# A change to a kernel

A Trainium2 kernel in raw Bass. Each change is traced through the code before it is run; then its result is given, and at the end why.

## The inputs

From the reference program:

~~~python
D_MODEL = 2048
BATCH = 1
SEQ = 256
DEPTH = 2
HEAD_DIM = 128
N_HEADS = D_MODEL // HEAD_DIM
N_HEADS_A = N_HEADS // 2
N_HEADS_B = N_HEADS - N_HEADS_A
N_HEADS_C = N_HEADS
DILATED_CONFIGS = ((128, 1), (512, 4), (2048, 16))
MOBA_BLOCK = 256
MOBA_TOPK = 3
MOBA_Q_CHUNK = 16
FOX_Q_BLOCK = 128
FORGET_BIAS_MEAN = 2.0
ROT_DIM = HEAD_DIM // 4
ROPE_THETA = 500000.0
MEM_TOKENS = 256
MEM_HEADS = 4
MEM_HEAD_DIM = 128
D_FF = ((8 * D_MODEL // 3 + 255) // 256) * 256
CONV_WIDTH = 3
RMS_EPS = 1e-6
N_EVEN = (DEPTH + 1) // 2
N_ODD = DEPTH // 2
kernel_name = "hybrid_dilated_moba_fox_trunk"
_drawn_inputs = setup_inputs
def setup_inputs(seed: int = 0) -> dict:
    key = jax.random.key(seed)
    ks = jax.random.split(key, 24)
    f32 = jnp.float32
    def nrm(k, shape, fan_in):
        return jax.random.normal(k, shape, f32) * (fan_in ** -0.5)
    def gain(k, shape):
        return 1.0 + 0.02 * jax.random.normal(k, shape, f32)
    w_ab = (N_HEADS_A + N_HEADS_B) * HEAD_DIM
    w_c = N_HEADS_C * HEAD_DIM
    w_m = MEM_HEADS * MEM_HEAD_DIM
    x = jax.random.normal(ks[0], (BATCH, SEQ, D_MODEL), f32)
    mem = jax.random.normal(ks[1], (BATCH, MEM_TOKENS, D_MODEL), f32)
    positions = (jax.random.randint(ks[2], (BATCH, 1), 0, 1024, dtype=jnp.int32)
                 + jnp.arange(SEQ, dtype=jnp.int32)[None, :])
    return {
        "x": x,
        "mem": mem,
        "positions": positions,
        "w_in_ab": nrm(ks[3], (N_EVEN, D_MODEL, 3 * w_ab), D_MODEL),
        "w_out_ab": nrm(ks[4], (N_EVEN, w_ab, D_MODEL), w_ab),
        "w_in_c": nrm(ks[5], (N_ODD, D_MODEL, 3 * w_c + N_HEADS_C), D_MODEL),
        "b_f": FORGET_BIAS_MEAN + 0.5 * jax.random.normal(ks[6], (N_ODD, N_HEADS_C), f32),
        "w_out_c": nrm(ks[7], (N_ODD, w_c, D_MODEL), w_c),
        "g_mix_pre": gain(ks[8], (DEPTH, D_MODEL)),
        "g_mix_post": gain(ks[9], (DEPTH, D_MODEL)),
        "g_mem_kv": gain(ks[10], (DEPTH, D_MODEL)),
        "g_mem_pre": gain(ks[11], (DEPTH, D_MODEL)),
        "g_mem_post": gain(ks[12], (DEPTH, D_MODEL)),
        "w_mq": nrm(ks[13], (DEPTH, D_MODEL, w_m), D_MODEL),
        "w_mk": nrm(ks[14], (DEPTH, D_MODEL, w_m), D_MODEL),
        "w_mv": nrm(ks[15], (DEPTH, D_MODEL, w_m), D_MODEL),
        "w_mo": nrm(ks[16], (DEPTH, w_m, D_MODEL), w_m),
        "g_ffn_pre": gain(ks[17], (DEPTH, D_MODEL)),
        "g_ffn_post": gain(ks[18], (DEPTH, D_MODEL)),
        "w_up": nrm(ks[19], (DEPTH, D_MODEL, 2 * D_FF), D_MODEL),
        "conv_w": nrm(ks[20], (DEPTH, CONV_WIDTH, 2 * D_FF), CONV_WIDTH),
        "conv_b": 0.02 * jax.random.normal(ks[21], (DEPTH, 2 * D_FF), f32),
        "w_down": nrm(ks[22], (DEPTH, D_FF, D_MODEL), D_FF),
    }
def setup_inputs(seed=0):
    import zlib
    import numpy as np
    out = dict(_drawn_inputs(seed))
    spreads = {}
    factors = {'g_mix_post': 2.809,
     'g_mem_pre': 3.643,
     'g_mem_post': 3.461,
     'g_ffn_pre': 3.033,
     'g_ffn_post': 4.301,
     'conv_b': 3.005}
    for name, (base, spread) in spreads.items():
        noise = np.random.default_rng([zlib.crc32(name.encode()), seed]).standard_normal(out[name].shape)
        drawn = base * np.exp(spread * noise) if base else spread * noise
        out[name] = __import__('jax').numpy.asarray(drawn.astype(out[name].dtype))
    for name, factor in factors.items():
        out[name] = (out[name] * factor).astype(out[name].dtype)
    return out
~~~

## The kernel

This version passes the check below. Parts that the changes do not touch are left out, as marked.

~~~python
from contextlib import ExitStack
import numpy as np
import concourse.bass as bass
from concourse import mybir
F32 = mybir.dt.float32
F32R = mybir.dt.float32r
I32 = mybir.dt.int32
ALU = mybir.AluOpType
ACT = mybir.ActivationFunctionType
AX = mybir.AxisListType
P = 128
D = 2048
SEQ = 256
HALF = 2
KT = D // P
# ... lines 16 to 22 left out
SLAB_KT = 2
RING = 4
# ... lines 25 to 27 left out
GS = KT // SLAB_KT
# ... lines 29 to 50 left out
def build(nc, x, mem, positions, w_in_ab, w_out_ab, w_in_c, b_f, w_out_c,
# ... lines 52 to 56 left out
    with ctx:
# ... lines 58 to 69 left out
        raw = place("raw", [P, RING, SLAB_KT, N])
        w_hi = place("w_hi", [P, RING, SLAB_KT, N], F32R)
        w_lo = place("w_lo", [P, RING, SLAB_KT, N], F32R)
        a_at = cursor[0]
        a_hi = place("a_hi", [P, KT, SEQ], F32R)
        a_lo = place("a_lo", [P, KT, SEQ], F32R)
# ... lines 76 to 85 left out
        KB = 1024
        qkT = place("qkT", [P, 2 * HEADS, SEQ], at=big_at)
        v_sb = place("v_sb", [P, HALF, D], at=big_at + 32 * KB)
        m_hi = place("m_hi", [P, KT, SEQ], F32R, at=big_at + 48 * KB)
        m_lo = place("m_lo", [P, KT, SEQ], F32R, at=big_at + 64 * KB)
# ... lines 91 to 110 left out
        wf_raw = place("wf_raw", [P, KT, HEADS], at=y_at)
        wf_hi = place("wf_hi", [P, KT, HEADS], F32R, at=y_at + 1 * KB)
        wf_lo = place("wf_lo", [P, KT, HEADS], F32R, at=y_at + 2 * KB)
# ... lines 114 to 122 left out
        gT = place("gT", [P, len(GAINS), LAYERS, KT])
# ... lines 124 to 138 left out
        raw_landed = [sem(f"raw_landed_{i}") for i in range(RING)]
# ... lines 140 to 145 left out
        PER_LAYER = dict(
# ... lines 147 to 151 left out
            mem_landed=64, mem_t=8, m_hi=16, m_lo=16, mem_sq=8, mc=4, m_rstd=1, m_ev_a=3, m_ev_d=3, mqk_t=2,
# ... lines 153 to 161 left out
        NORM_STEPS = KT // SLAB_KT
# ... lines 163 to 194 left out
        def pair_heads(q):
            return (2 * q, 2 * q + 1) if 0 <= q < HEADS // 2 else ()
# ... lines 197 to 200 left out
        def _(sp):
            def slab(n, s, src):
                if not (isinstance(n, int) and n < RING):
                    sp.wait_ge(lo_ready, n - (RING - 1))
                sp.dma_start(raw[:, s], src.rearrange("(j p) n -> p j n", p=P)).then_inc(raw_landed[s], 16)
            def groups(n0, w, cols, slabs):
                for g, c0 in enumerate(cols):
                    for s in range(slabs):
                        n = n0 + g * slabs + s
                        slab(n, n % RING, w[s * SLAB_KT * P:(s + 1) * SLAB_KT * P, c0:c0 + N])
            def groups_loop(n0, w, count, col0, stride, slabs, pair=1):
                with sp.Fori(0, count) as i:
                    for g in range(pair):
                        for s in range(slabs):
                            k = g * slabs + s
                            slab(i * (pair * slabs) + (n0 + k), k % RING,
                                 w[s * SLAB_KT * P:(s + 1) * SLAB_KT * P, bass.ds(i * stride + (col0 + g * N), N)])
            sp.dma_start(ident[:], identity).then_inc(small_landed, 16)
            for a, g in enumerate((g_mix_pre, g_mem_kv, g_mem_pre, g_ffn_pre)):
                sp.dma_start(gain_in[a * LAYERS * KT:(a + 1) * LAYERS * KT, :],
                             g.rearrange("l (t p) -> (l t) p", p=P)).then_inc(small_landed, 16)
            w_ins, w_outs = (w_in_ab[0], w_in_c[0]), (w_out_ab[0], w_out_c[0])
            for L in range(LAYERS):
# ... lines 224 to 226 left out
                for s in range(GS):
# ... lines 228 to 231 left out
                    slab(qkv + s, (qkv + s) % RING, w_in[s * SLAB_KT * P:(s + 1) * SLAB_KT * P, 0:N])
# ... lines 233 to 267 left out
                with sp.Fori(0, FF_GROUPS) as i:
                    for g in range(2):
                        for s in range(GS):
                            k = g * GS + s
                            slab(i * (2 * GS) + (n0 + PHASE["up"] + k), k % RING,
# ... lines 273 to 282 left out
        def _(act):
            def split(n, s):
                act.wait_ge(raw_landed[s], landed(n, s))
                if not (isinstance(n, int) and n < RING):
                    act.wait_ge(slab_used, n - (RING - 1))
                act.activation(w_hi[:, s], raw[:, s], ACT.Copy).then_inc(hi_ready, 1)
            def landed(n, s):
                if isinstance(n, int):
                    return 16 * (n // RING + 1)
                return (n - s) * (16 // RING) + 16
            def ahead(n, s=None):
                if isinstance(n, int) and n + AHEAD >= TOTAL_SLABS:
                    return
                split(n + AHEAD, (n + AHEAD) % RING if s is None else (s + AHEAD) % RING)
# ... lines 297 to 321 left out
            def start(sub, n):
                split(n + 2, (n + 2) % RING)
                norm_hi(sub, 2)
                split(n + 3, (n + 3) % RING)
                for i in range(LEAD, 2 * LEAD + 1):
                    norm_hi(sub, i)
                for s in range(2, GS):
                    split(n + s + 2, (n + s + 2) % RING)
# ... lines 330 to 342 left out
            def tail(sub, after, e):
                ahead(e - 4)
# ... lines 345 to 347 left out
                ahead(e - 3)
# ... lines 349 to 352 left out
                ahead(e - 2)
# ... lines 354 to 357 left out
                ahead(e - 1)
# ... lines 359 to 363 left out
            for L in range(LAYERS):
# ... lines 365 to 383 left out
                        .then_inc(LS(L, "qk_st_a"), 1)
                def qk_group(G, par, n):
                    for s in range(GS):
                        if s == 0:
                            qk_evac(G - 1, 1 - par)
                        if s == 4:
                            qk_store(G - 1)
                        ahead(n + s, s)
                if L == 0:
                    act.wait_ge(sem("angles"), 1)
                    act.activation(sin_t[:], ang[:, 4], ACT.Sin).then_inc(sem("tables"), 1)
                    act.activation(cos_t[:], ang[:, 5], ACT.Sin, bias=half_pi[:], scale=-1.0).then_inc(sem("tables"), 1)
                qk_group(1, 1, n + GS)
                with act.Fori(1, 4) as i:
                    for k in range(2):
                        qk_group(i * 2 + k, k, i * (2 * GS) + (n + k * GS))
                def v_evac(vg):
                    act.wait_ge(slab_used, n0 + PHASE["qkv"] + (9 + vg) * GS)
                    act.activation(v_sb[:, 0, vg * N:(vg + 1) * N], acc[:, vg % 2, 0, :], ACT.Copy,
                                   scale=stat(1, 0, 1)).then_inc(LS(L, "v_ev_a"), 1)
                def load_mem(c):
                    act.dma_start(mem_in[:], mem[0, :, c * N:(c + 1) * N].rearrange("(h p) n -> p h n", p=P))\
                        .then_inc(LS(L, "mem_landed"), 16)
                def mem_step(q):
                    if q == -4:
                        load_mem(0)
                    if not 0 <= q < 4 * D_GROUPS:
                        return
                    c, r = q // 4, q % 4
                    if r in (1, 2):
                        m = 2 * c + r - 1
                        act.wait_ge(*LV(L, "mem_t", m + 1))
                        for j in range(SLAB_KT):
                            kt = SLAB_KT * m + j
                            act.activation(m_hi[:, kt, :], tp[:, m % 2, j * SEQ:(j + 1) * SEQ], ACT.Copy,
                                           scale=gT[:, 1, L, kt:kt + 1]).then_inc(LS(L, "m_hi"), 1)
                    if r == 2:
                        for h in range(HALF):
                            square(mem_in[:, h, :], h, c, (0, 8), junk, LS(L, "mem_sq"))
                        if c + 1 < D_GROUPS:
                            act.wait_ge(*LV(L, "mem_sq", HALF * (c + 1)))
                            load_mem(c + 1)
                for vg in range(4):
                    for s in range(GS):
                        if s == 0:
                            if vg == 0:
                                qk_evac(7, 1)
                            else:
                                v_evac(vg - 1)
                        if s == 4 and vg == 0:
                            qk_store(7)
                        if L and vg == 1 and s == 2:
                            act.wait_ge(*LV(L, "tables_landed", 16 * 8))
                            act.activation(wf_hi[:], wf_raw[:], ACT.Copy).then_inc(LS(L, "wf_hi"), 1)
                        if L and vg == 2 and s == 4:
                            act.wait_ge(*LV(L, "fg", 3))
                            act.activation(fabs[:], fabs[:], ACT.Exp, scale=-1.0).then_inc(LS(L, "fe"), 1)
                            act.wait_ge(*LV(L, "fe", 1))
                            act.activation(fabs[:], fabs[:], ACT.Ln, bias=1.0).then_inc(LS(L, "fe"), 1)
                        mem_step((vg - 1) * GS + s)
                        ahead(n + (8 + vg) * GS + s)
                def o_hi(h):
                    act.wait_ge(*LV(L, "o_t", h + 1))
                    act.activation(a_hi[:, h, :], acc[:, 1, h % 2, 0:SEQ], ACT.Copy).then_inc(LS(L, "o_hi"), 1)
                def probs(h):
                    act.wait_ge(*LV(L, "row_max", h + 1))
                    o = 8 * (h % 4)
                    for t, (a, b) in enumerate(((0, W0), (W0, W0 + W1))):
                        act.activation(prob[:, h % 4, a:b], prob[:, h % 4, a:b], ACT.Exp,
                                       bias=stats[:, 2, o + 2 + t:o + 3 + t],
                                       accum_out=stats[:, 2, o + 4 + t:o + 5 + t]).then_inc(LS(L, "exp"), 1)
                def prob_store(h):
                    act.wait_ge(*LV(L, "p_t", h + 1))
                    if h >= 2:
# ... lines 458 to 464 stand in the diff
                def attend_last(q):
                    for h in pair_heads(q - 1):
                        prob_store(h)
                n = n0 + PHASE["mk"]
                for s in range(GS):
# ... lines 470 to 477 stand in the diff
                            y_square(sub, g - 1, h, n + g * slabs)
                    if 1 <= g < D_GROUPS - 1 and s == 1:
                        gain_chunk(sub, g + 1)
                def m_evac(n_done, par, dst, scale, done):
                    act.wait_ge(slab_used, n_done)
                    act.activation(dst[:, 0, :], acc[:, par, 0, :], ACT.Copy, scale=scale).then_inc(done, 1)
                def m_store(k, dst):
                    act.wait_ge(*LV(L, "mqk_t", k + 1))
                    act.activation(dst[:, 0:2, :], aux[:, 0, :].rearrange("p (a b) -> p a b", a=2), ACT.Copy)\
                        .then_inc(LS(L, "mqk_st_a"), 1)
                n = n0 + PHASE["out"]
                for g in range(D_GROUPS):
                    for s in range(GS):
                        y_group(mix, g, s, GS, n)
                        if g * GS + s >= D_GROUPS * GS - TAIL:
                            continue
                        if g == 0:
# ... lines 495 to 503 stand in the diff
                n = n0 + PHASE["mq"]
                tail(mix, mm, n)
                start(mm, n)
                def m_probs(h):
                    act.wait_ge(*LV(L, "m_max", h + 1))
                    for t in range(HALF):
                        act.activation(mprob[:, h, t * SEQ:(t + 1) * SEQ], tp[:, h % 2, t * SEQ:(t + 1) * SEQ],
                                       ACT.Exp, scale=SCALE, bias=stats[:, 2, 8 * h + 2 + t:8 * h + 3 + t],
                                       accum_out=stats[:, 2, 8 * h + 4 + t:8 * h + 5 + t])\
                            .then_inc(LS(L, "m_exp"), 1)
                def m_prob_store(h):
                    act.wait_ge(*LV(L, "mp_t", h + 1))
                    act.activation(mprobT[:, h, :], aux[:, h % 2, :], ACT.Copy).then_inc(LS(L, "mp_st"), 1)
                n = n0 + PHASE["mv"]
                for s in range(GS):
                    if s == 0:
                        act.wait_ge(*SV(mm, "rstd", 1))
                        m_evac(n, 0, mq_stage, stat(1, 0, 1), LS(L, "m_ev_a"))
                    if s == 1:
                        m_store(1, mqT)
                    if s >= 4:
                        m_prob_store(s - 4)
                    if 2 <= s < 2 + MEM_HEADS:
                        m_probs(s - 2)
                    ahead(n + s)
                act.wait_ge(*LV(L, "mv_half", 1))
                act.activation(mv_sb[:, 0, :], acc[:, 1, 0, :], ACT.Copy, scale=stat(1, 2, 3)).then_inc(LS(L, "m_ev_a"), 1)
                for h in range(MEM_HEADS):
                    act.wait_ge(*LV(L, "mo_t", h + 1))
                    act.activation(a_hi[:, h, :], m_out(h), ACT.Copy).then_inc(LS(L, "mo_hi"), 1)
                n = n0 + PHASE["mo"]
                for g in range(2):
                    for s in range(MEM_GS):
                        y_group(mm, g, s, MEM_GS, n)
                        if g * MEM_GS + s < D_GROUPS * MEM_GS - TAIL:
                            ahead(n + g * MEM_GS + s)
                n = n0 + PHASE["up"]
                tail(mm, ffn, n)
                start(ffn, n)
                def u_evac(k, G, dst, par):
                    act.wait_ge(slab_used, G * GS + (n0 + PHASE["up"] + GS))
                    if not (isinstance(G, int) and G < 2):
                        act.wait_ge(*LV(L, "u_t", G - 1))
                    act.activation(dst[:, 0, :], acc[:, par, 0, :], ACT.Copy, scale=stat(1, 0, 1))\
                        .then_inc(LS(L, "u_ev_a"), 1)
                def conv_tap(G, src, dst, par, i):
                    act.wait_ge(*LV(L, "u_t", G + 1))
                    if not (isinstance(i, int) and i == 0):
                        act.wait_ge(*LV(L, "hid_lo", i))
                    for j in range(4):
                        c = i * 4 + (j + par * FF_KT)
                        act.activation(dst[:, j, :], src[:, j // 2, (j % 2) * SEQ:(j % 2 + 1) * SEQ], ACT.Identity,
                                       scale=tap(CW - 1, c), bias=tap(CW, c)).then_inc(LS(L, "tap_a"), 1)
                def tap(t, c):
                    return convT[:, t, bass.ds(c, 1)]
                def silu(i):
                    act.wait_ge(*LV(L, "conv_done", i * 16 + 8))
                    act.activation(conv_gate[:], conv_gate[:], ACT.Silu).then_inc(LS(L, "silu"), 1)
                def hid_hi_part(i):
                    act.wait_ge(*LV(L, "prod", i + 1))
                    act.activation(hid_hi[:, bass.ds(i * 4, 4), :], conv_val[:], ACT.Copy).then_inc(LS(L, "hid_hi"), 1)
                def val_tail(i, q):
                    if q == 0:
                        u_evac(1, i * 2 + 1, u_val, 1)
                    if q == 3:
                        conv_tap(i * 2 + 1, aux, conv_val, 1, i)
                    if q == 5:
                        hid_hi_part(i)
                def up_pair(i, n, first):
                    for q in range(GS if first else 0, 2 * GS):
                        if not first:
                            val_tail(i - 1, q)
                        if q == GS:
# ... lines 577 to 583 left out
                        ahead(n + q, q)
# ... lines 585 to 588 left out
                for g in range(D_GROUPS):
                    for s in range(FF_GS):
# ... lines 591 to 593 left out
                        if g * FF_GS + s < D_GROUPS * FF_GS - TAIL:
                            ahead(n + g * FF_GS + s)
                tail(ffn, ("mix", L + 1) if L + 1 < LAYERS else None, n + D_GROUPS * FF_GS)
        @block.vector
        def _(dve):
# ... lines 599 to 601 left out
            def ahead(n, s=None):
                if isinstance(n, int) and n + AHEAD >= TOTAL_SLABS:
                    return
                split(n + AHEAD, (n + AHEAD) % RING if s is None else (s + AHEAD) % RING)
# ... lines 606 to 628 left out
            def start(sub, n):
                norm_add(sub, 3)
                norm_add(sub, 4)
                split(n + 2, (n + 2) % RING)
# ... lines 633 to 637 left out
                split(n + 3, (n + 3) % RING)
# ... lines 639 to 641 left out
                for s in range(2, GS):
                    if 2 * LEAD + s < ITEMS:
                        norm_add(sub, 2 * LEAD + s)
                    split(n + s + 2, (n + s + 2) % RING)
                    if 2 * LEAD + s - 1 < ITEMS:
                        norm_lo(sub, 2 * LEAD + s - 1)
            def tail(sub, after, e):
                ahead(e - 4)
# ... lines 650 to 652 left out
                ahead(e - 3)
# ... lines 654 to 659 left out
                ahead(e - 2)
# ... lines 661 to 664 left out
                ahead(e - 1)
# ... lines 666 to 674 left out
            for L in range(LAYERS):
# ... lines 676 to 736 left out
                def qk_group(G, par, n):
                    for s in range(GS):
# ... lines 739 to 742 left out
                        ahead(n + s, s)
# ... lines 744 to 751 left out
                def mem_step(q):
                    if 0 <= q < 4 * D_GROUPS and q % 4 in (1, 2):
                        m = 2 * (q // 4) + q % 4 - 1
                        dve.wait_ge(*LV(L, "m_hi", SLAB_KT * (m + 1)))
                        for j in range(SLAB_KT):
                            kt = SLAB_KT * m + j
                            dve.scalar_tensor_tensor(out=m_lo[:, kt, :], in0=tp[:, m % 2, j * SEQ:(j + 1) * SEQ],
                                                     scalar=gT[:, 1, L, kt:kt + 1], in1=m_hi[:, kt, :].bitcast(F32),
                                                     op0=ALU.mult, op1=ALU.subtract).then_inc(LS(L, "m_lo"), 1)
                for vg in range(4):
                    for s in range(GS):
                        if s == 0:
                            if vg == 0:
                                qk_evac(7, 1)
                            else:
                                v_evac(vg - 1)
                        if s == 4 and vg == 0:
                            qk_store(7)
                        if L and vg == 1 and s == 2:
                            dve.wait_ge(*LV(L, "wf_hi", 1))
                            dve.tensor_tensor(wf_lo[:], wf_raw[:], wf_hi[:].bitcast(F32), ALU.subtract)\
                                .then_inc(LS(L, "wf_lo"), 1)
                        if L and vg == 1 and s == 6:
                            fg = LS(L, "fg")
                            dve.wait_ge(*LV(L, "fg_mm", 1))
                            dve.tensor_copy(fabs[:], aux[0:HEADS, 1, 0:SEQ]).then_inc(LS(L, "fg_st"), 1)
                            dve.wait_ge(*LV(L, "fg_st", 1))
                            dve.tensor_tensor(fones[:], aux[0:HEADS, 0, 0:SEQ], fabs[:], ALU.mult).then_inc(LS(L, "fg_st"), 1)
                            dve.wait_ge(*LV(L, "fg_st", 2))
                            dve.tensor_scalar(fz[:], fones[:], bf_sb[:], None, ALU.add).then_inc(fg, 1)
                            dve.tensor_scalar(fneg[:], fones[:], bf_sb[:], 0.0, ALU.add, ALU.min).then_inc(fg, 1)
                            dve.wait_ge(fg, 2)
                            dve.scalar_tensor_tensor(out=fabs[:], in0=fneg[:], scalar=-2.0, in1=fz[:],
                                                     op0=ALU.mult, op1=ALU.add).then_inc(fg, 1)
                            dve.memset(fones[:], 1.0).then_inc(LS(L, "fg_st"), 1)
                            dve.memset(fb[:].bitcast(F32), 0.0).then_inc(LS(L, "fg_st"), 1)
                            dve.tensor_tensor(sel[:], ident[0:P // 2, 0:HEADS], ident[0:P // 2, 32:32 + HEADS], ALU.add)\
                                .then_inc(LS(L, "fg_st"), 1)
                        if L and vg == 3 and s == 1:
                            fg = LS(L, "fg")
                            dve.wait_ge(*LV(L, "fe", 2))
                            dve.tensor_tensor(fz[:], fabs[:], fneg[:], ALU.subtract).then_inc(fg, 1)
                            dve.wait_ge(fg, 4)
                            dve.wait_ge(*LV(L, "fg_st", 5))
                            dve.tensor_tensor_scan(fneg[:], fones[:], fz[:], 0.0, ALU.mult, ALU.add).then_inc(fg, 1)
                            dve.wait_ge(fg, 5)
                            dve.tensor_scalar(fbias[:], fneg[:], 1.0 / SCALE, None, ALU.mult).then_inc(fg, 1)
                            dve.wait_ge(fg, 6)
                            dve.tensor_copy(fb[0:HEADS, :], fbias[:]).then_inc(fg, 1)
                            dve.wait_ge(fg, 7)
                            dve.tensor_tensor(fb[32:32 + HEADS, :], fbias[:], fb[0:HEADS, :].bitcast(F32), ALU.subtract)\
                                .then_inc(LS(L, "fbias"), 1)
                        mem_step((vg - 1) * GS + s)
                        ahead(n + (8 + vg) * GS + s)
                def scores(h):
                    mask = 1 if (L == 0 and h < HEADS // 2) else 0
                    if h == 0:
                        dve.wait_ge(*LV(L, "tables_landed", 16 * (8 if L else 6)))
                    if h >= 4:
                        dve.wait_ge(*LV(L, "p_t", h - 3))
                    dve.wait_ge(*LV(L, "s", h + 1))
                    o = 8 * (h % 4)
                    for t, (a, b) in enumerate(((0, W0), (W0, W0 + W1))):
                        dve.tensor_tensor_reduce(prob[:, h % 4, a:b], tp[:, h % 2, a:b], masks[:, mask, a:b],
                                                 SCALE, 3.0 * MASKED, ALU.add, ALU.max,
                                                 stats[:, 2, o + t:o + t + 1]).then_inc(LS(L, "s_max"), 1)
                    dve.wait_ge(*LV(L, "s_max", 2 * (h + 1)))
                    dve.tensor_scalar(stats[:, 2, o + 2:o + 4], stats[:, 2, o:o + 2], -1.0, None, ALU.mult)\
                        .then_inc(LS(L, "row_max"), 1)
                def normalise(h):
                    o = 8 * (h % 4)
                    dve.wait_ge(*LV(L, "exp", 2 * (h + 1)))
                    dve.reciprocal(stats[:, 2, o + 6:o + 8], stats[:, 2, o + 4:o + 6]).then_inc(LS(L, "recip"), 1)
                    dve.wait_ge(*LV(L, "recip", h + 1))
                    for t, (a, b) in enumerate(((0, W0), (W0, W0 + W1))):
                        dve.tensor_scalar(prob[:, h % 4, a:b], prob[:, h % 4, a:b],
                                          stats[:, 2, o + 6 + t:o + 7 + t], None, ALU.mult)\
                            .then_inc(LS(L, "p"), 1)
                def o_lo(h):
                    dve.wait_ge(*LV(L, "o_hi", h + 1))
                    dve.tensor_tensor(a_lo[:, h, :], acc[:, 1, h % 2, 0:SEQ], a_hi[:, h, :].bitcast(F32),
                                      ALU.subtract).then_inc(LS(L, "o_lo"), 1)
# ... lines 834 to 840 stand in the diff
                        normalise(h)
                n = n0 + PHASE["mk"]
                for s in range(GS):
                    if s == 0:
                        v_evac(3)
                    attend_first(s)
                    ahead(n + s)
                    attend_last(s)
                def m_evac(n_done, par, dst, scale, done):
                    dve.wait_ge(slab_used, n_done)
                    dve.tensor_scalar(dst[:, 1, :], acc[:, par, 1, :], scale, None, ALU.mult).then_inc(done, 1)
                def m_store(k, dst):
                    dve.wait_ge(*LV(L, "mqk_t", k + 1))
                    dve.tensor_copy(dst[:, 2:4, :], aux[:, 1, :].rearrange("p (a b) -> p a b", a=2))\
                        .then_inc(LS(L, "mqk_st_d"), 1)
                n = n0 + PHASE["out"]
                for g in range(D_GROUPS):
                    for s in range(GS):
                        if g and s == 0:
                            for h in range(HALF):
                                y_gain(mix, g - 1, h)
                        if g * GS + s >= D_GROUPS * GS - TAIL:
                            continue
                        if g == 0:
                            if s == 0:
                                dve.wait_ge(*LV(L, "m_rstd", 1))
                                m_evac(n, 0, mk_stage, stat(1, 3, 4), LS(L, "m_ev_d"))
                            attend_first(GS + s)
                            if s == 4:
                                m_store(0, mkT)
                            if s == 6:
                                dve.wait_ge(*LV(L, "conv_t", 1))
                                dve.tensor_copy(convT[:], tp[:, 0, 0:(CW + 1) * FF_TILES]
                                                .rearrange("p (t c) -> p t c", t=CW + 1)).then_inc(LS(L, "conv_st"), 1)
                        ahead(n + g * GS + s)
                n = n0 + PHASE["mq"]
                tail(mix, mm, n)
                start(mm, n)
                def m_scores(h):
                    dve.wait_ge(*LV(L, "ms", h + 1))
                    o = 8 * h
                    dve.tensor_reduce(stats[:, 2, o:o + 2], tp[:, h % 2, :].rearrange("p (t k) -> p t k", t=HALF),
                                      AX.X, ALU.max).then_inc(LS(L, "ms_max"), 1)
                    dve.wait_ge(*LV(L, "ms_max", h + 1))
                    dve.tensor_scalar(stats[:, 2, o + 2:o + 4], stats[:, 2, o:o + 2], -SCALE, None, ALU.mult)\
                        .then_inc(LS(L, "m_max"), 1)
                def m_normalise(h):
                    o = 8 * h
                    dve.wait_ge(*LV(L, "m_exp", 2 * (h + 1)))
                    dve.reciprocal(stats[:, 2, o + 6:o + 8], stats[:, 2, o + 4:o + 6]).then_inc(LS(L, "m_recip"), 1)
                    dve.wait_ge(*LV(L, "m_recip", h + 1))
                    for t in range(HALF):
                        pr = mprob[:, h, t * SEQ:(t + 1) * SEQ]
                        dve.tensor_scalar(pr, pr, stats[:, 2, o + 6 + t:o + 7 + t], None, ALU.mult)\
                            .then_inc(LS(L, "mp"), 1)
                n = n0 + PHASE["mv"]
                for s in range(GS):
                    if s == 0:
                        dve.wait_ge(*SV(mm, "rstd", 1))
                        m_evac(n, 0, mq_stage, stat(1, 1, 2), LS(L, "m_ev_d"))
                    if s == 1:
                        m_store(1, mqT)
                    if 2 <= s < 2 + MEM_HEADS:
                        m_scores(s - 2)
                    if 3 <= s < 3 + MEM_HEADS:
                        m_normalise(s - 3)
                    ahead(n + s)
                m_evac(n + GS, 1, mv_sb, stat(1, 3, 4), LS(L, "m_ev_d"))
                for h in range(MEM_HEADS):
                    dve.wait_ge(*LV(L, "mo_hi", h + 1))
                    dve.tensor_tensor(a_lo[:, h, :], m_out(h), a_hi[:, h, :].bitcast(F32), ALU.subtract)\
                        .then_inc(LS(L, "mo_lo"), 1)
                n = n0 + PHASE["mo"]
                for g in range(2):
                    for s in range(MEM_GS):
# ... lines 916 to 918 left out
                        ahead(n + g * MEM_GS + s)
# ... lines 920 to 959 left out
                def up_pair(i, n, first):
                    for q in range(GS if first else 0, 2 * GS):
# ... lines 962 to 969 left out
                        ahead(n + q, q)
# ... lines 971 to 974 left out
                for g in range(D_GROUPS):
                    for s in range(FF_GS):
# ... lines 977 to 981 left out
                        if g * FF_GS + s < D_GROUPS * FF_GS - TAIL:
                            ahead(n + g * FF_GS + s)
# ... lines 984 to 986 left out
            ahead(e - 4)
            ahead(e - 3)
# ... lines 989 to 1041 left out
        def _(pe):
# ... lines 1043 to 1053 left out
            def slab(n, slot, par, k0, kts, hi, lo, ready=None):
                pe.wait_ge(lo_ready, n + 1)
                for h in range(HALF):
                    last = half_slab(h, slot, par, k0, kts, hi, lo, ready if h == 0 else None)
                last.then_inc(slab_used, 1)
# ... lines 1059 to 1080 left out
            def start(sub, n):
                for s in range(LEAD):
                    pe.wait_ge(lo_ready, n + s + 1)
                    half_slab(0, (n + s) % RING, 0, SLAB_KT * s, KT, a_hi, a_lo, a_ready(sub, s))
                    if s >= 1:
                        norm_turn(sub, LEAD + s - 1)
                for s in range(LEAD):
                    half_slab(1, (n + s) % RING, 0, SLAB_KT * s, KT, a_hi, a_lo, a_ready(sub, LEAD + s))\
# ... lines 1089 to 1092 left out
                for s in range(LEAD, GS):
                    slab(n + s, (n + s) % RING, 0, SLAB_KT * s, KT, a_hi, a_lo, a_ready(sub, LEAD + s))
                    if LEAD + s + 3 < ITEMS:
                        norm_turn(sub, LEAD + s + 3)
            def tail(sub, after, e, kts, hi, lo):
                per = kts // SLAB_KT
                for h in range(HALF):
                    for k in range(TAIL):
# ... lines 1101 to 1106 left out
                        last = half_slab(h, (e - TAIL + k) % RING, g % 2, SLAB_KT * s, kts, hi, lo)
# ... lines 1108 to 1120 left out
            for L in range(LAYERS):
# ... lines 1122 to 1140 left out
                def qk_group(G, par, n):
                    qk_free(G)
                    for s in range(GS):
                        if s == 3:
                            qk_turn(G - 1, 1 - par)
                        slab(n + s, s % RING, par, SLAB_KT * s, KT, a_hi, a_lo)
# ... lines 1147 to 1150 left out
                for vg in range(4):
                    if vg < 2:
                        qk_free(8 + vg)
                    else:
                        pe.wait_ge(*LV(L, "v_ev_a", vg - 1))
                        pe.wait_ge(*LV(L, "v_ev_d", vg - 1))
                    for s in range(GS):
                        if s == 3 and vg == 0:
                            qk_turn(7, 1)
                        if L and vg == 1 and s == 4:
                            pe.wait_ge(*LV(L, "wf_lo", 1))
                            o = aux[0:HEADS, 0, 0:SEQ]
                            for kt in range(KT):
                                pe.matmul(o, wf_hi[:, kt, :], a_hi[:, kt, :], start=(kt == 0), stop=False)
                                pe.matmul(o, wf_lo[:, kt, :], a_hi[:, kt, :], start=False, stop=False)
                                pe.matmul(o, wf_hi[:, kt, :], a_lo[:, kt, :], start=False, stop=(kt == KT - 1))
                            for h in range(HALF):
                                last = pe.matmul(aux[0:HEADS, 1, h * P:(h + 1) * P],
                                                 stat(1, h, h + 1).to_broadcast([P, HEADS]), ident[:],
                                                 start=True, stop=True)
                            last.then_inc(LS(L, "fg_mm"), 1)
                        slab(n + (8 + vg) * GS + s, s % RING, vg % 2, SLAB_KT * s, KT, a_hi, a_lo)
                        q = (vg - 1) * GS + s
                        if 0 <= q < 4 * D_GROUPS and q % 4 in (0, 1):
                            m = 2 * (q // 4) + q % 4
                            if q % 4 == 0:
                                pe.wait_ge(*LV(L, "mem_landed", 16 * (q // 4 + 1)))
                            if m == 0:
                                pe.wait_ge(*LV(L, "qk_st_a", 8))
                                pe.wait_ge(*LV(L, "qk_st_d", 8))
                            if m >= 2:
                                pe.wait_ge(*LV(L, "m_lo", SLAB_KT * (m - 1)))
                            transposes(lambda j, h: tp[:, m % 2, j * SEQ + h * P:j * SEQ + (h + 1) * P],
                                       lambda j, h: mem_in[:, h, (2 * (m % 2) + j) * P:(2 * (m % 2) + j + 1) * P],
                                       SLAB_KT, LS(L, "mem_t"))
                def slots(h):
                    if L:
                        return h, HEADS + h
                    q = (h // 8) * 16 + h % 8
                    return q, q + 8
                def scores(h):
                    q, k = slots(h)
                    if h == 0 and L:
                        pe.wait_ge(*LV(L, "fbias", 1))
                    if h >= 2:
                        pe.wait_ge(*LV(L, "s_max", 2 * (h - 1)))
                    for t, (a, b) in enumerate(((0, W0), (W0, W0 + W1))):
                        o = tp[:, h % 2, a:b]
                        last = pe.matmul(o, qkT[:, q, t * P:(t + 1) * P], qkT[:, k, 0:b - a], start=True, stop=(L == 0))
                        if L:
                            last = pe.matmul(o, sel[:, h:h + 1].to_broadcast([P // 2, P]), fb[:, 0:b - a],
                                             start=False, stop=True)
                    last.then_inc(LS(L, "s"), 1)
                def turn_probs(h):
                    pe.wait_ge(*LV(L, "p", 2 * (h + 1)))
                    if h >= 2:
                        pe.wait_ge(*LV(L, "p_st", h - 1))
                    for k in range(3):
                        last = pe.transpose(aux[:, h % 2, k * P:(k + 1) * P], prob[:, h % 4, k * P:(k + 1) * P], ident[:])
                    last.then_inc(LS(L, "p_t"), 1)
                def values(h):
                    pe.wait_ge(*LV(L, "p_st", h + 1))
                    if h == 0:
                        pe.wait_ge(*LV(L, "v_ev_a", 4))
                        pe.wait_ge(*LV(L, "v_ev_d", 4))
                    if h >= 2:
                        pe.wait_ge(*LV(L, "o_lo", h - 1))
                    o = acc[:, 1, h % 2, 0:SEQ]
                    cols = slice(h * P, (h + 1) * P)
                    pe.matmul(o, v_sb[:, 0, cols], probT[:, h % 2, 0:SEQ], start=True, stop=False)
                    pe.matmul(o[:, P:SEQ], v_sb[:, 1, cols], probT[:, h % 2, SEQ:SEQ + P], start=False, stop=True)\
                        .then_inc(LS(L, "o_t"), 1)
                n = n0 + PHASE["mk"]
                pe.wait_ge(*LV(L, "v_ev_a", 3))
                pe.wait_ge(*LV(L, "v_ev_d", 3))
                pe.wait_ge(*LV(L, "m_lo", KT))
# ... lines 1227 to 1235 stand in the diff
                    pe.wait_ge(*LV(L, "m_ev_a", 1 + k))
                    pe.wait_ge(*LV(L, "m_ev_d", 1 + k))
                    transposes(lambda j, h: aux[:, j // 2, (j % 2) * SEQ + h * P:(j % 2) * SEQ + (h + 1) * P],
                               lambda j, h: src[:, h, j * P:(j + 1) * P], 4, LS(L, "mqk_t"))
                n = n0 + PHASE["out"]
                for g in range(D_GROUPS):
                    y_free(mix, g)
                    for s in range(GS):
                        if g == 0:
                            for h in pair_heads(GS + s - 2):
                                values(h)
                            for h in pair_heads(GS + s - 1):
                                turn_probs(h)
                            if s == 0:
                                pe.wait_ge(*LV(L, "m_ev_a", 1))
                                pe.wait_ge(*LV(L, "m_ev_d", 1))
                            if s == 3:
                                pe.wait_ge(*LV(L, "p_st", HEADS))
                                m_turn(0, mk_stage)
                            if s == 5:
                                pe.wait_ge(*LV(L, "tables_landed", 96))
                                for t in range(CW + 1):
                                    last = pe.transpose(tp[:, 0, t * FF_TILES:(t + 1) * FF_TILES], conv_in[:, t, :],
                                                        ident[0:FF_TILES, 0:FF_TILES])
                                last.then_inc(LS(L, "conv_t"), 1)
                            pe.wait_ge(*LV(L, "o_lo", SLAB_KT * (s + 1)))
                        if g * GS + s >= D_GROUPS * GS - TAIL:
                            break
                        slab(n + g * GS + s, s % RING, g % 2, SLAB_KT * s, KT, a_hi, a_lo)
                n = n0 + PHASE["mq"]
                pe.wait_ge(*LV(L, "conv_st", 1))
                pe.wait_ge(*LV(L, "mqk_st_a", 1))
                pe.wait_ge(*LV(L, "mqk_st_d", 1))
                tail(mix, mm, n, KT, a_hi, a_lo)
                start(mm, n)
                def m_scores(h):
                    if h == 0:
                        for k in ("mqk_st_a", "mqk_st_d"):
                            pe.wait_ge(*LV(L, k, 2))
                    if h >= 2:
                        pe.wait_ge(*LV(L, "m_exp", 2 * (h - 1)))
                    for t in range(HALF):
                        last = pe.matmul(tp[:, h % 2, t * SEQ:(t + 1) * SEQ], mqT[:, h, t * P:(t + 1) * P], mkT[:, h, :],
                                         start=True, stop=True)
                    last.then_inc(LS(L, "ms"), 1)
                def m_turn_probs(h):
                    pe.wait_ge(*LV(L, "mp", 2 * (h + 1)))
                    if h >= 2:
                        pe.wait_ge(*LV(L, "mp_st", h - 1))
                    for t in range(HALF):
                        for b in range(HALF):
                            last = pe.transpose(aux[:, h % 2, b * SEQ + t * P:b * SEQ + (t + 1) * P],
                                                mprob[:, h, t * SEQ + b * P:t * SEQ + (b + 1) * P], ident[:])
                    last.then_inc(LS(L, "mp_t"), 1)
                n = n0 + PHASE["mv"]
                for s in range(GS):
                    if s == 1:
                        m_turn(1, mq_stage)
                    if 2 <= s < 2 + MEM_HEADS:
                        m_scores(s - 2)
                    if s >= 4:
                        m_turn_probs(s - 4)
                    if s < GS - 2:
                        slab(n + s, s % RING, 1, SLAB_KT * s, KT, m_hi, m_lo)
                for h in range(HALF):
                    for s in (GS - 2, GS - 1):
                        pe.wait_ge(lo_ready, n + s + 1)
                        last = half_slab(h, s % RING, 1, SLAB_KT * s, KT, m_hi, m_lo)
                        if h:
                            last.then_inc(slab_used, 1)
                    if h == 0:
                        last.then_inc(LS(L, "mv_half"), 1)
                pe.wait_ge(*LV(L, "m_exp", 2 * MEM_HEADS))
                for b in range(HALF):
# ... lines 1310 to 1317 left out
                for g in range(2):
                    for s in range(MEM_GS):
                        k = g * MEM_GS + s
                        slab(n + k, k % RING, g % 2, SLAB_KT * s, MEM_KT, a_hi, a_lo,
# ... lines 1322 to 1336 left out
                def up_pair(i, n, first):
                    for q in range(GS if first else 0, 2 * GS):
# ... lines 1339 to 1344 left out
                        slab(n + q, q % RING, q // GS, SLAB_KT * (q % GS), KT, a_hi, a_lo)
# ... lines 1346 to 1349 left out
                for g in range(D_GROUPS):
# ... lines 1351 to 1353 left out
                    for s in range(FF_GS):
# ... lines 1355 to 1361 left out
                        slab(n + k, k % RING, g % 2, SLAB_KT * s, FF_KT, hid_hi, hid_lo)
# ... lines 1363 to 1395 left out
~~~

## The check

Each version is built for the chip and then run in the instruction-level simulator with its race detector on. The run must end, and the outputs must be finite and agree with the reference within bounds. A version can fail by a data race, a semaphore race, a deadlock, NaN or inf, wrong values, a read of memory that it has not written, or a refusal by the build. The simulator fills memory that was never written with NaN and refuses most reads of bytes that still belong to an earlier tile.

## Change 1, to the kernel above

~~~diff
--- before.py
+++ after.py
@@ -458,7 +458,7 @@
                         act.wait_ge(*LV(L, "o_t", h - 1))
                     act.activation(probT[:, h % 2, :], aux[:, h % 2, 0:W0 + W1], ACT.Copy).then_inc(LS(L, "p_st"), 1)
                 def attend_first(q):
-                    for h in pair_heads(q - 2):
+                    for h in pair_heads(q - 3):
                         o_hi(h)
                     for h in pair_heads(q):
                         probs(h)
@@ -470,8 +470,8 @@
                     if s == 0:
                         v_evac(3)
                     attend_first(s)
+                    ahead(n + s)
                     attend_last(s)
-                    ahead(n + s)
                 def y_group(sub, g, s, slabs, n):
                     if g and s == 0:
                         for h in range(HALF):
@@ -495,9 +495,9 @@
                             if s == 0:
                                 act.wait_ge(*LV(L, "m_rstd", 1))
                                 m_evac(n, 0, mk_stage, stat(1, 2, 3), LS(L, "m_ev_a"))
+                            attend_first(GS + s)
                             if s == 0:
                                 attend_last(GS)
-                            attend_first(GS + s)
                             if s == 4:
                                 m_store(0, mkT)
                         ahead(n + g * GS + s)
@@ -834,7 +834,7 @@
                 def attend_first(q):
                     for h in pair_heads(q):
                         scores(h)
-                    for h in pair_heads(q - 2):
+                    for h in pair_heads(q - 3):
                         o_lo(h)
                 def attend_last(q):
                     for h in pair_heads(q):
@@ -1227,9 +1227,9 @@
                 for s in range(GS):
                     for h in pair_heads(s):
                         scores(h)
+                    slab(n + s, s % RING, 0, SLAB_KT * s, KT, m_hi, m_lo)
                     for h in pair_heads(s - 2):
                         values(h)
-                    slab(n + s, s % RING, 0, SLAB_KT * s, KT, m_hi, m_lo)
                     for h in pair_heads(s - 1):
                         turn_probs(h)
                 def m_turn(k, src):
~~~

### Trace

1. The diff, hunk by hunk.
 - ACT `attend_first`: `o_hi` moves from pair q-2 to pair q-3 (reads `acc[:,1,h%2]`, writes `a_hi`, semaphores `o_t`, `o_hi`).
 - ACT mk loop: `ahead(n + s)` now precedes `attend_last(s)` (`w_hi`, `slab_used`, `hi_ready` against `p_t`, `o_t`, `p_st`).
 - ACT out phase: `attend_first(GS + s)` now precedes `attend_last(GS)`.
 - DVE `attend_first`: `o_lo` moves to pair q-3 (`a_lo`, `o_lo`).
 - PE mk loop: `slab(n + s...)` now runs before `values(pair s-2)` (`acc[:,0]` against `acc[:,1]`, `slab_used`).

2. Are all heads still covered? `pair_heads` gives pairs 0..7. In mk, q=0..7 handles o_hi/o_lo pairs 0..4 (q=3..7). In out with g=0, `attend_first(GS + s)` has q=8..15, so q=8,9,10 handle pairs 5,6,7. The guard `continue` sits at the end of the last group and does not touch g=0. `o_lo` reaches 16 by s=2. All sixteen heads are covered.

3. Does the later o_lo starve `values`? `values(h)` waits `o_lo >= h-1` for h>=2. In mk iteration s it runs heads 2(s-2) and 2(s-2)+1, which need o_lo through all of pair s-3, exactly what DVE does in its own iteration s.
 - s=2: values 0,1 need `p_st` 1,2 (ACT iteration 1) and `v_ev_a`/`v_ev_d` 4; no o_lo.
 - s=3: PE issues scores 6,7, then slab n+3, then values 2,3, needing o_lo 1,2. DVE first does scores 6,7: `s` 7,8 were issued before the PE block, and `p_t` 3,4 come from PE iteration 2. Then o_lo 0,1 wait `o_hi` 1,2. ACT iteration 3 starts with o_hi 0,1 on `o_t` 1,2 from PE iteration 2. No cycle.
 - s=7: values 10,11 need o_lo 9,10, from pair 4, done by `attend_first(7)`. Same shape.

4. ACT `prob_store` in iteration s handles heads 2s-2 and 2s-1. It waits `p_t` 2s-1, 2s and `o_t` 2s-3, 2s-2. The latter belong to pair s-2, whose values PE runs in iteration s before turning pair s-1. Those values need o_hi of pair s-3, which ACT issued earlier in the same iteration. `turn_probs` for head 2s-1 needs `p_st` 2s-2, an earlier pair. Its `p` count comes from DVE normalise of pair s-1 in iteration s-1. Closed.

5. Could the moved `ahead` block ACT? `split` waits `slab_used >= n-(RING-1)`. The AHEAD constant is left out, but `start` uses n+s+2; with 2, the count n+s-1 concerns slabs through n+s-2. PE issues even slab n+s-1 in iteration s-1, so a value of 3 would also clear. PE's slab n+s was split at least two iterations earlier, and now stands ahead of waits rather than behind them. DVE `ahead` depends on ACT's share, which now follows only attend_first; DVE has already issued the scores and o_lo that ACT needs there or later.

6. Entry to out is the likely place for a deadlock. PE s=0 runs values 12,13: `p_st` 13,14 come from ACT `attend_last(7)`, and `o_lo` 11,12 from pair 5. ACT does m_evac, then o_hi 10,11 (`o_t` 11,12 from mk iteration 7), then prob_store 14,15. DVE does m_evac, then o_lo 10,11. Values 12,13 proceed, then turn 14,15, then the stores clear with `o_t` 13,14. With the old order the stores would have stood before o_hi 10; the third hunk removes that cycle. Both m_evac calls wait only `m_rstd` and `slab_used` n, the mk slabs; the producer of `m_rstd` is left out and its wait position is unchanged.

7. s=1: values 14,15 need o_lo 13,14, from `attend_first(9)` handling pair 6, with `o_t` 13,14 present. s=2: pair 7. PE's `o_lo >= 2*(s+1)` needs 2,4,6 early, and 16 at s=7. Each is reached. `m_turn` at s=3 waits `p_st` 16, reached in ACT s=0.

8. Memory hazards. Values write bank `acc[:,1,h%2]` only after o_lo of h-2, which itself follows o_hi, so ACT, DVE and PE never meet there. The mk slab uses `acc[:,0]`, different banks, so moving it cannot clear another group's written-bits. The first `values` write follows v_evac(3) through its waits. `probT` is guarded by `o_t >= h-1`, and `aux` by `p_st >= h-1`. `a_hi[:,h]` is overwritten only after `o_t`, later in PE order than the v slabs; the Trainium skill's TensorE page states matmuls complete in program order. Out slabs read `a_hi`/`a_lo` behind the o_lo wait.

9. Does the earlier `slab_used` expose a reuse? Count n no longer implies values 10,11 are finished. Printed m_evac writes only `mk_stage`; `v_sb` and `probT` were needed by later heads even before the change, so a safe alias there is implausible. Scores still precede the slab, so `qkT` reads stay covered. SP's omitted loads are not visible.

10. Weighing: no cycle, race or missing head follows from the printed lines. The riskiest point is values 12,13 waiting on pair 5 at out s=0, closed by `attend_first(GS + s)` standing before `attend_last(GS)`. The forecast is a pass, with a small remainder for a reuse hidden in unseen lines.

Verdict before the run: it passes the check (chance of passing: 91 in 100).

### Result

The version passed the check.

## Why change 1 passed

A near version deadlocked:

~~~text
DeadlockException: Deadlock detected!
simulate(): machine quiescent with 27 timeline(s) still parked — deadlock:
  core 0 I-2093: parked on SemWait { wait: SyncWait { sync_type: semaphore, id: 134, ant_name: Some("p_t"), wait_mode: sem_ge_imm, wait_value: Some(15), wait_reg: None }, receive_overhead_ns: 4 }
  core 0 I-419: parked on SemWait { wait: SyncWait { sync_type: semaphore, id: 105, ant_name: Some("lo_ready"), wait_mode: sem_ge_imm, wait_value: Some(107), wait_reg: None }, receive_overhead_ns: 0 }
[cut]
~~~

From that version to this one:

~~~diff
--- before.py
+++ after.py
@@ -496,7 +496,7 @@
                                 act.wait_ge(*LV(L, "m_rstd", 1))
                                 m_evac(n, 0, mk_stage, stat(1, 2, 3), LS(L, "m_ev_a"))
+                            attend_first(GS + s)
                             if s == 0:
                                 attend_last(GS)
-                            attend_first(GS + s)
                             if s == 4:
                                 m_store(0, mkT)
~~~

The change delays `o_hi` and `o_lo` from pair q-2 to pair q-3, so pair 5 (heads 10, 11) is still open when the out phase starts. At s=0 PE runs `values(12)`, which waits `o_lo` 11. That count is DVE's `o_lo(10)`, which waits `o_hi` 11, which is ACT's `o_hi(10)` inside `attend_first(GS + s)`. Only after `values(12)` and `values(13)` does PE reach `turn_probs(14)`, which raises `p_t` to 15.

The near version put `attend_last(GS)` first. ACT then stands in `prob_store(14)` on `act.wait_ge(*LV(L, "p_t", h + 1))`, and `o_hi(10)` waits behind it on the same queue. The cycle is ACT, PE, DVE, ACT. The message prints `p_t` with `wait_value: Some(15)`, which fits this wait; the `lo_ready` 107 entry is likely a follower, and the cut list does not show the PE and DVE waits.

Here `attend_first(GS + s)` stands first. `o_hi(10)` needs `o_t` 11, given by `values(10)` in mk iteration 7, so it can run. The kernel before the change could keep the old order because pair q-2 had already issued `o_hi` for pair 5 at q=7. The rule comes from the code: each engine's program order plus the semaphore waits.

The trace in hindsight. The forecast was right. Step 6 decided it: it names heads 12 and 13 waiting on pair 5, and predicts the near version's cycle under the old order. Step 9 is false in "Printed m_evac writes only `mk_stage`": later calls write `mq_stage` and `mv_sb`; the two calls at the out phase's first slab write `mk_stage`. Step 5 rested on the left-out AHEAD, and step 9 on a guess that an alias was "implausible" with SP's loads unseen. The pass settles both for the simulator only. A run on a chip is not run.

To carry over. When a pipelined stage is moved one iteration later, recheck the boundary where the next phase begins: the delayed producer must stand before any wait on its own queue that needs its result through the other engines.
